# A change to a kernel

A Trainium2 kernel in raw Bass. Each change is traced through the code before it is run; then its result is given, and at the end why.

## The inputs

From the reference program:

~~~python
D_MODEL = 2048
BATCH = 1
SEQ = 256
DEPTH = 1
DEC_BATCH = 8
DEC_SEQ = 4
PAST_LEN = 256
PAGE_SIZE = 128
HEAD_DIM = 128
N_HEADS = D_MODEL // HEAD_DIM
H_A = N_HEADS // 2
H_M = N_HEADS - H_A
W_A = H_A * HEAD_DIM
W_M = H_M * HEAD_DIM
MIX_WIDTH = W_A + W_M
QK_M = 2 * W_M
N_IN = 3 * W_A + H_A + QK_M + 2 * W_M + 2 * H_M
D_FF = 128 * ((8 * D_MODEL // 3 + 127) // 128)
CONV_W = 4
MLSTM_CHUNK = 64
Q_BLOCK = 128
EPS = 1e-6
ATTN_SCALE = HEAD_DIM ** -0.5
kernel_name = 'fox_mlstm_parallel_heads_macaron_step'
~~~

The reference program's inputs, by name, type and shape:

~~~text
x_prompt: float32 [1, 256, 2048]
x_sample: float32 [8, 4, 2048]
cache_k: float32 [1, 20, 128, 8, 128]
cache_v: float32 [1, 20, 128, 8, 128]
cache_logf: float32 [1, 20, 128, 8]
state_conv: float32 [1, 8, 3, 2048]
state_C: float32 [1, 8, 8, 128, 128]
state_n: float32 [1, 8, 8, 128]
state_m: float32 [1, 8, 8]
page_table: int32 [8, 2]
g_ffn1: float32 [1, 2048]
w1_gate: float32 [1, 2048, 5504]
w1_up: float32 [1, 2048, 5504]
w1_down: float32 [1, 5504, 2048]
g_mix: float32 [1, 2048]
w_in: float32 [1, 2048, 7192]
b_fox_f: float32 [1, 8]
b_m_i: float32 [1, 8]
b_m_f: float32 [1, 8]
conv_w: float32 [1, 4, 2048]
conv_b: float32 [1, 2048]
g_q: float32 [1, 128]
g_k: float32 [1, 128]
g_out_a: float32 [1, 8, 128]
g_out_m: float32 [1, 8, 128]
w_out: float32 [1, 2048, 2048]
g_ffn2: float32 [1, 2048]
w2_gate: float32 [1, 2048, 5504]
w2_up: float32 [1, 2048, 5504]
w2_down: float32 [1, 5504, 2048]
~~~

## The kernel

This version passes the check below. Parts that the changes do not touch are left out, as marked.

~~~python
from contextlib import ExitStack
import concourse.bass as bass
from concourse import mybir
from concourse.alu_op_type import AluOpType as ALU
F32 = mybir.dt.float32
F32R = mybir.dt.float32r
I32 = mybir.dt.int32
ACT = mybir.ActivationFunctionType
AX = mybir.AxisListType
P = 128
D = 2048
KD = D // P
TP = 256
NB = 8
TS = 4
SM = NB * TS
T = TP + SM
H = 8
HD = 128
NPG = 2
CHUNK = 23
CW = 4
QK = 2 * H * HD
EPS = 1e-6
SCALE = float(HD) ** -0.5
BIG = 1.0e30
N_IN = 7192
COL_F_A = 3 * H * HD
COL_M = COL_F_A + H
COL_I_M = N_IN - 2 * H
UW = 1024
SLOTS = 4
NBANK = 8
EXT = CW - 1 + TP
EXTS = CW - 1 + TS
EXTW = EXT + NB * EXTS
TT = [(0, P), (1, P), (2, SM)]
class Group:
    def __init__(self, turn, index, nk, real, tiles):
        self.turn, self.index, self.real, self.tiles = turn, index, real, tiles
        self.turns = nk // SLOTS
        self.width = P * len(tiles)
# ... lines 43 to 56 left out
def build(nc, A, O):
# ... lines 58 to 60 left out
    def sem(name):
        if name not in sems:
            sems[name] = ctx.enter_context(nc.semaphore(name))
        return sems[name]
    def area(side):
        scope = ExitStack()
        return scope, lambda name, shape, dt=F32: scope.enter_context(nc.sbuf_tensor(name, shape, dt, side=side))
    def twin(side, alloc, name, shape):
        scope, s_ = area(side)
        with scope:
            rounded = s_(name + "_r", shape, F32R)
        return alloc(name, shape), rounded
    ctx.enter_context(nc.allow_non_contiguous_dma(reason="a few small transposed state vectors"))
    keep, t_ = area("left")
    ctx.enter_context(keep)
    ident, ones = t_("ident", [P, P]), t_("ones", [P, P])
    upper = t_("upper", [P, P])
    neg_upper, neg_ones = t_("neg_upper", [P, P]), t_("neg_ones", [P, P])
# ... lines 79 to 91 left out
    G = t_("G", [P, 3, 3 * H])
    LF = t_("LF", [P, 3, 2 * H])
    pages_sb = t_("pages_sb", [1, NB * NPG], I32)
    X = t_("X", [P, KD, T])
# ... lines 96 to 106 left out
    ps = ctx.enter_context(nc.psum_tensor("ps", [P, NBANK, 512], F32))
    V_FFN, V_MIX, V_CB, V_CW, V_GQ, V_GK, V_GA, V_GM = (0, 32), 16, 48, 64, 128, 129, 130, 138
# ... lines 109 to 112 left out
    def operand_memory(name):
        scope, r_ = area("right")
        with scope:
            return r_(name + "_hi", [P, KD, T], F32R), r_(name + "_lo", [P, KD, T], F32R)
# ... lines 117 to 121 left out
    C = r_("C", [P, 2, NB, HD])
# ... lines 123 to 128 left out
    def swiglu_memory(n):
        scope, l_ = area("left")
        with scope:
            x = x0 if n == 0 else (l_("x1_hi", [P, KD, T], F32R), l_("x1_lo", [P, KD, T], F32R))
            return dict(x=x, hid=(l_(f"hid_hi{n}", [P, CHUNK, T], F32R), l_(f"hid_lo{n}", [P, CHUNK, T], F32R)),
                        gate=l_(f"gate{n}", [P, 4, T]), up=l_(f"up{n}", [P, 4, T]))
    mem = [swiglu_memory(0)]
    scope_mixer, m_ = area("left")
    with scope_mixer:
        ya = m_("ya", [P, H, T])
        scope, l_ = area("left")
        with scope:
# ... lines 141 to 162 left out
            VRING = len(v_page)
# ... lines 164 to 193 left out
    bank_done, banks_free = sem("bank_done"), sem("banks_free")
    small_loaded, pool_const = sem("small_loaded"), sem("pool_const")
    out_stored = sem("out_stored")
    G_A, G_M, G_O = groups["in_a"].index, groups["in_m"].index, groups["out"].index
    def wait_bank(eng, g, turn, gi, b):
        n = len(g.tiles)
        if b < n - 1:
            eng.wait_ge(bank_done, gi * (NBANK - 1) + (b + 1 if b < n - 2 else NBANK - 1))
        else:
            eng.wait_ge(w_used, (turn + g.turns) * 2 + 2)
    X_OP = (mem[0]["x"], (xm_hi, xm_lo), mem[1]["x"])
# ... lines 205 to 212 left out
    def tiles_of(w):
        return w[0].rearrange("(k p) n -> k p n", p=P)
# ... lines 215 to 218 left out
        def load_turn(turn, slots, parts, fresh=False):
            for s in slots:
                if not fresh:
                    sp.wait_ge(w_hi_ready, turn * SLOTS + (s + 1 - SLOTS))
                    sp.wait_ge(w_lo_ready, turn * SLOTS + (s + 1 - SLOTS))
                for c, src in parts(s):
                    sp.dma_start(w_raw[:, s, c:c + src.shape[-1]], src).then_inc(w_loaded[s], 32 // len(parts(s)))
        def load_group(g, turn, unit_src, start=0):
            whole = g.real // SLOTS
            with sp.Fori(start, whole) as kt:
                load_turn(turn + kt, range(SLOTS), lambda s: unit_src(kt * SLOTS + s))
            if whole < g.turns:
                load_turn(turn + whole, range(SLOTS), lambda s: unit_src(min(whole * SLOTS + s, g.real - 1)))
        def load_swiglu(n):
            def gate_up(col, w):
                return lambda k: [(0, wg[n][k, :, bass.ds(col, w)]), (w, wu[n][k, :, bass.ds(col, w)])]
            def down(k0, col):
                return lambda k: [(0, wd[n][k + k0, :, bass.ds(col, UW)])]
# ... lines 237 to 256 left out
        def columns(w, col, n):
            return lambda k: [(0, w[k, :, bass.ds(col, n)])]
# ... lines 259 to 273 left out
        def load_page(cache, p, dst, loaded):
            pid = sp.value_load(pages_sb[0:1, p:p + 1], min_val=0, max_val=cache.shape[1] - 1)
            sp.dma_start(dst, cache[0][bass.ds(pid, 1), :, :, :].rearrange("a s h d -> (a s) (h d)")).then_inc(
                loaded, 16)
        def load_first_pages():
            sp.wait_ge(small_loaded, 16 * 16)
            sp.wait_ge(banks_free, NBANK + G_A * NBANK)
            for p in range(3):
                load_page(A["cache_k"], p, page[:, p, :], sem(f"page_loaded{p}"))
# ... lines 283 to 298 left out
            def load_state(h):
                sp.dma_start(C[:, h % 2, :, :], A["state_C"][0, :, h, :, :].rearrange("b d e -> d b e")).then_inc(
                    sem(f"C_loaded{h % 2}"), 16)
# ... lines 302 to 319 left out
    SUM_QK, SUM_Y = 0, 16
    @block.gpsimd
    def _(pool):
        nc.gpsimd.memset(ones[:, :], 1.0).then_inc(pool_const, 1)
        nc.gpsimd.memset(ident[:, :], 0.0).then_inc(pool_const, 1)
        pool.wait_ge(pool_const, 2)
        nc.gpsimd.affine_select(out=upper[:, :], in_=ones[:, :], compare_op=ALU.is_ge, fill=0.0, base=0,
                                pattern=[[1, P]], channel_multiplier=-1)
        nc.gpsimd.affine_select(out=lower[:, :], in_=ones[:, :], compare_op=ALU.is_ge, fill=0.0, base=0,
                                pattern=[[-1, P]], channel_multiplier=1)
        nc.gpsimd.affine_select(out=block4[:, :].rearrange("p (b t) -> p b t", t=TS),
                                in_=ones[0:SM, 0:SM].rearrange("p (b t) -> p b t", t=TS), compare_op=ALU.is_ge,
                                fill=0.0, base=0, pattern=[[-TS, NB], [0, TS]], channel_multiplier=1)
        nc.gpsimd.affine_select(out=ident[:, :], in_=ident[:, :], compare_op=ALU.not_equal, fill=1.0, base=0,
                                pattern=[[-1, P]], channel_multiplier=1).then_inc(pool_const, 1)
        pool.wait_ge(pool_const, 3)
        nc.gpsimd.affine_select(out=block4[:, :].rearrange("p (b t) -> p b t", t=TS),
                                in_=block4[:, :].rearrange("p (b t) -> p b t", t=TS), compare_op=ALU.is_ge,
                                fill=0.0, base=TS - 1, pattern=[[TS, NB], [0, TS]],
                                channel_multiplier=-1).then_inc(pool_const, 1)
        def small(dst, src):
            pool.dma_start(dst, src).then_inc(small_loaded, 16)
# ... lines 342 to 356 left out
        def store(dst, src):
            pool.dma_start(dst, src).then_inc(out_stored, 16)
# ... lines 359 to 426 left out
    NGRP = {"c": 1, "a": 5, "b": 5}
    EARLY = KD // 2
    @block.scalar
    def _(act):
        def split_hi(turn, slot, width):
            act.wait_ge(w_loaded[slot], turn * 32 + 32)
            if not (isinstance(turn, int) and turn == 0):
                act.wait_ge(w_used, turn * 2 + (slot // 2 + 1))
            nc.scalar.copy(w_hi[:, slot, 0:width], w_raw[:, slot, 0:width]).then_inc(w_hi_ready, 1)
        def split_turns(g, turn, n, after):
            with act.Fori(1, n) as kt:
                for s in range(SLOTS):
                    split_hi(turn + kt, s, g.width)
            split_pair(turn + n, 0, after)
        def split_pair(turn, s, width):
            split_hi(turn, s, width)
            split_hi(turn, s + 1, width)
        def split_groups(g, n, after, last=False):
            split_turns(g, g.turn, n * g.turns, after)
            if not last:
                split_pair(g.turn + n * g.turns, 2, after)
        def square(i, src):
            if i >= 4:
                act.wait_ge(sem("sum_done"), i - 3)
            nc.scalar.activation(sq_ring[i % 4], src, ACT.Square).then_inc(sem("sq_ready"), 1)
        def operand_hi(t, dst):
            act.wait_ge(sem("xn_tmp"), t + 1)
            nc.scalar.copy(dst[:, t, :], xt[:, t % 2, :]).then_inc(sem("xn_hi"), 1)
        def x_hi(i, t):
            x_final(act, i, t)
            gain = (V_FFN[0], V_MIX, V_FFN[1])[i] + t
            nc.scalar.activation(X_OP[i][0][:, t, :], X[:, t, :], ACT.Copy,
                                 scale=vecs[:, gain:gain + 1]).then_inc(sem("xn_hi"), 1)
        def x_square(i, t):
            x_final(act, i, t)
            if t >= 3:
                act.wait_ge(sem("x_added"), (KD - 1) * i + t - 2)
            elif i >= 1:
                act.wait_ge(sem("x_added"), (KD - 1) * i)
            nc.scalar.activation(x_acc if t == 0 else x_sq[t % 2], X[:, t, :], ACT.Square).then_inc(sem("x_squared"), 1)
        def sqrt(i, out, src):
            act.wait_ge(sem("mean_ready"), i + 1)
            nc.scalar.activation(out, src, ACT.Sqrt).then_inc(sem("sqrt_ready"), 1)
# ... lines 470 to 505 left out
                def silus(i):
                    for j in range(len(g.tiles) // 2):
                        act.wait_ge(sem("gate_scaled"), i * 4 + (t0 + j + 1))
                        nc.scalar.activation(gate[:, j, :], gate[:, j, :], ACT.Silu).then_inc(sem("silu_ready"), 1)
# ... lines 510 to 545 left out
        def head_square(j):
            square(SUM_QK + j, (qa if j < H else ka)[:, j % H, :])
        def natural_copy(dst, bank, i, made, name):
            t, half, n = i // 2, i % 2, TT[i // 2][1]
            act.wait_ge(sem(made), i + 1)
            nc.scalar.copy(dst[0:n, t, half * 512:half * 512 + 512], ps[0:n, bank, :]).then_inc(sem(name), 1)
        for i in range(1, 4):
            turn0 = g.turn + i * g.turns
# ... lines 554 to 588 left out
        def p_exp(h):
            act.wait_ge(sem("s_masked"), h + 1)
            b = h % 2
            for q, c0, c1 in ((0, 0, P), (1, P, 384)):
                nc.scalar.activation(Sm[:, b, c0:c1], Sm[:, b, c0:c1], ACT.Exp, bias=nmx[:, b, q:q + 1],
                                     accum_out=den[:, b, q:q + 1]).then_inc(sem("p_exp"), 1)
        def pt_copy(h):
            act.wait_ge(sem("pt_done"), h + 1)
            if h >= 2:
                act.wait_ge(sem("o_done"), h - 1)
            nc.scalar.copy(PT[:, h % 2, :], ps[:, 2 + h % 2, 0:384]).then_inc(sem("pt_ready"), 1)
        def keys_copy(p):
            act.wait_ge(sem("kpT_done"), 2 * p + 1)
            if p >= 2:
                act.wait_ge(sem("sT_done"), p - 1)
            nc.scalar.copy(kpT[:, p % 2, 0:512], ps[:, 5, :]).then_inc(sem("kpT_lo"), 1)
# ... lines 605 to 642 left out
        for b in range(2):
            act.wait_ge(sem("s_all_done"), b + 1)
            nc.scalar.copy(s_all[:, 4 * b:4 * b + 4, :, :], ps[:, 6 + b, 0:384].rearrange(
                "p (h r s) -> p h r s", h=4, r=3)).then_inc(sem("s_all_ready"), 1)
        act.wait_ge(sem("ws_logits"), 1)
        nc.scalar.activation(Ws[:, :, :], Ws[:, :, :], ACT.Exp).then_inc(sem("ws_exp"), 1)
# ... lines 649 to 684 left out
    def _(dve):
        chain = [0]
        def link(ins):
            chain[0] += 1
            ins.then_inc(sem("dve_chain"), 1)
            dve.wait_ge(sem("dve_chain"), chain[0])
        def split_lo(turn, slot, width):
            dve.wait_ge(w_hi_ready, turn * SLOTS + (slot + 1))
            nc.vector.tensor_tensor(w_lo[:, slot, 0:width], w_raw[:, slot, 0:width], w_hi[:, slot, 0:width].bitcast(F32),
                                    ALU.subtract).then_inc(w_lo_ready, 1)
        def split_turns(g, turn, n, after):
            with dve.Fori(1, n) as kt:
                for s in range(SLOTS):
                    split_lo(turn + kt, s, g.width)
            split_pair(turn + n, 0, after)
        def split_pair(turn, s, width):
            split_lo(turn, s, width)
            split_lo(turn, s + 1, width)
# ... lines 703 to 709 left out
        def head_norm(j, x, gain):
            dve.wait_ge(sem("spread_done"), j + 1)
            bank = j % 2 + (6 if j < 2 * H else 1)
            return lambda out: nc.vector.scalar_tensor_tensor(out, x, gain, ps[:, bank, 0:T], ALU.mult, ALU.mult)
        def parts(x, hi, lo):
            link(nc.vector.tensor_copy(hi, x))
            return nc.vector.tensor_tensor(lo, x, hi.bitcast(F32), ALU.subtract)
        def operand_lo(t, dst_hi, dst_lo):
            dve.wait_ge(sem("xn_hi"), 32 + t + 1)
            nc.vector.tensor_tensor(dst_lo[:, t, :], xt[:, t % 2, :], dst_hi[:, t, :].bitcast(F32),
                                    ALU.subtract).then_inc(sem("xn_ready"), 1)
        def x_lo(i, t):
            dve.wait_ge(sem("xn_hi"), (0, 16, 48)[i] + t + 1)
            gain = (V_FFN[0], V_MIX, V_FFN[1])[i] + t
            hi, lo = X_OP[i]
            nc.vector.scalar_tensor_tensor(lo[:, t, :], X[:, t, :], vecs[:, gain:gain + 1], hi[:, t, :].bitcast(F32),
                                           ALU.mult, ALU.subtract).then_inc(sem("xn_ready"), 1)
        def x_add(i, t):
            dve.wait_ge(sem("x_squared"), KD * i + t + 1)
            if t >= 2:
                dve.wait_ge(sem("x_added"), (KD - 1) * i + t - 1)
            if t >= 1:
                nc.vector.tensor_tensor(x_acc, x_acc, x_sq[t % 2], ALU.add).then_inc(sem("x_added"), 1)
# ... lines 733 to 769 left out
        def first_half(g, scale):
            split_turns(g, g.turn, g.turns, UW)
            residual(g, 0, scale)
            split_pair(g.turn + g.turns, 2, UW)
# ... lines 774 to 830 left out
        def residual(g, half, scale):
            for b in range(NBANK):
                wait_bank(dve, g, half * g.turns + g.turn, half + g.index, b)
                x = X[:, half * NBANK + b, :]
                nc.vector.scalar_tensor_tensor(x, ps[:, b, 0:T], scale, x, ALU.mult, ALU.add).then_inc(banks_free, 1)
# ... lines 836 to 838 left out
        nc.vector.memset(G[:, :, :], 0.0)
        dve.wait_ge(pool_const, 4)
        nc.vector.tensor_scalar(neg_upper[:, :], upper[:, :], -1.0, None, ALU.mult)
        for c in (0, 2 * P):
# ... lines 843 to 881 left out
        def gates_to_rows():
            dve.wait_ge(sem("gates_done"), 1)
            nc.vector.tensor_tensor(gates_row[:, :], ps[0:3 * H, 6, 0:T], rsx[0:3 * H, :], ALU.mult).then_inc(
                sem("gates_row_ready"), 1)
        def gates_biased():
            dve.wait_ge(sem("gates_t_done"), 1)
            nc.vector.tensor_tensor(G[:, 0:2, :], ps[:, 7, 0:48].rearrange("p (t g) -> p t g", t=2),
                                    b_gates[:, :].unsqueeze(1).to_broadcast([P, 2, 3 * H]), ALU.add)
            link(nc.vector.tensor_tensor(G[0:SM, 2, :], ps[0:SM, 7, 48:72], b_gates[0:SM, :], ALU.add))
            nc.vector.scalar_tensor_tensor(a, gf, -1.0, gf, ALU.mult, ALU.max).then_inc(sem("abs_ready"), 1)
# ... lines 892 to 898 left out
        def log1p_end():
            for c in range(15, 1, -2):
                link(nc.vector.scalar_tensor_tensor(a, a, 1.0 / c, z, ALU.add, ALU.mult))
            link(nc.vector.scalar_tensor_tensor(e, a, 1.0, e, ALU.add, ALU.mult))
            link(nc.vector.tensor_scalar(z, gf, 0.0, None, ALU.min))
            nc.vector.scalar_tensor_tensor(LF[:, :, :], e, -2.0, z, ALU.mult, ALU.add).then_inc(sem("lf_ready"), 1)
        def head_roots():
            dve.wait_ge(sem("sum_done"), SUM_QK + 2 * H)
            link(rsqrt_mean(2, root, rs[0:H, :, :], xt[0:H, :, :], ps[0:H, 6:8, 0:T], HD))
            parts(root, *root_parts).then_inc(sem("root_ready"), 1)
        def k_norm(h):
            head_norm(h, ka[:, h, :], vecs[:, V_GK:V_GK + 1])(ka[:, h, :]).then_inc(sem("qk_normed"), 1)
        def q_norm(h):
            head_norm(H + h, qa[:, h, :], gq_scaled[:, :])(qa[:, h, :]).then_inc(sem("qk_normed"), 1)
        def c_out():
            dve.wait_ge(sem("c_done"), 1)
            link(nc.vector.tensor_copy(neg_c[:, :], ps[0:H, 6, 0:TP]))
            parts(neg_c[:, :], *neg_c_parts).then_inc(sem("neg_c_ready"), 1)
        def in_a_out(i):
            for b in range(6):
                wait_bank(dve, g, g.turn + i * g.turns, g.index + i, b)
                dst, j = (qa, ka, ya)[(6 * i + b) // H], (6 * i + b) % H
                nc.vector.tensor_tensor(dst[:, j, :], ps[:, b, 0:T], rsx[:, :], ALU.mult).then_inc(
                    banks_free, 1 if b < 5 else 3)
# ... lines 923 to 970 left out
        def o_copy(h):
            dve.wait_ge(sem("o_done"), h + 1)
            nc.vector.tensor_copy(ya[:, h, 0:TP], ps[:, 4, 0:TP]).then_inc(sem("ya_ready"), 1)
        def keys_copy(p):
            dve.wait_ge(sem("kpT_done"), 2 * p + 2)
            if p >= 2:
                dve.wait_ge(sem("sT_done"), p - 1)
            nc.vector.tensor_copy(kpT[:, p % 2, 512:1024], ps[:, 7, :]).then_inc(sem("kpT_hi"), 1)
# ... lines 979 to 1091 left out
                    nc.vector.tensor_tensor(ext[:, j, CW - 1:EXT], ps[:, b, 0:TP], rsx[:, 0:TP], ALU.mult)
                    nc.vector.tensor_tensor(
                        ext[:, j, EXT:EXTW].rearrange("p (b r) -> p b r", r=EXTS)[:, :, CW - 1:EXTS],
                        ps[:, b, TP:T].rearrange("p (b t) -> p b t", t=TS),
                        rsx[:, TP:T].rearrange("p (b t) -> p b t", t=TS), ALU.mult).then_inc(banks_free, 1)
                else:
                    nc.vector.tensor_tensor((vm if i == 2 else om)[:, b, :], ps[:, b, 0:T], rsx[:, :],
                                            ALU.mult).then_inc(banks_free, 1)
            split_pair(g.turn + (i + 1) * g.turns, 2, UW)
            if i < 2:
                dve.wait_ge(banks_free, NBANK + (g.index + i + 1) * NBANK)
                x = ext[:, i * H:(i + 1) * H, :]
                nc.vector.tensor_copy(conv_last[:, i * H:(i + 1) * H, 0:3], x[:, :, EXT - 3:EXT]).then_inc(sem("conv_last"), 1)
                nc.vector.tensor_copy(conv_last[:, i * H:(i + 1) * H, 3:27].rearrange("p j (b r) -> p j b r", r=3),
                                      x[:, :, EXT:EXTW].rearrange("p j (b r) -> p j b r", r=EXTS)[:, :, :, TS:EXTS]
                                      ).then_inc(sem("conv_last"), 1)
        nc.vector.memset(vmn[:, 0:2, :, HD:HD + 1], 1.0).then_inc(sem("vmn_ones"), 1)
        for i in range(6):
            t, half, n = i // 2, i % 2, TT[i // 2][1]
            dve.wait_ge(sem("vmT_done"), i + 1)
            nc.vector.tensor_copy(vmn[0:n, t, 4 * half:4 * half + 4, 0:HD],
                                  ps[0:n, i, :].rearrange("p (h d) -> p h d", h=4)).then_inc(sem("vmn_ready"), 1)
        for b in range(4):
            dve.wait_ge(sem("conv_rows_done"), b + 1)
            nc.vector.tensor_copy(conv_rows[:, b * 512:(b + 1) * 512], ps[0:27, 2 + b, :]).then_inc(sem("conv_rows_ready"), 1)
        dve.wait_ge(sem("nat_done"), 1)
        nc.vector.tensor_copy(nat[:, :, :], ps[:, 1, 0:48].rearrange("p (a h) -> p a h", h=H)).then_inc(sem("nat_ready"), 1)
        dve.wait_ge(sem("s_all_ready"), 2)
        link(nc.vector.tensor_tensor(Ws[:, :, :], s_all[0:SM, :, 1, :], mask4_t[:, :].unsqueeze(1).to_broadcast([SM, H, SM]), ALU.add))
        nc.vector.tensor_tensor(Ws[:, :, :], Ws[:, :, :], nat[0:SM, 2, :].unsqueeze(2).to_broadcast([SM, H, SM]),
                                ALU.add).then_inc(sem("ws_logits"), 1)
        link(nc.vector.tensor_tensor(qw[:, :, :], ext[:, 0:H, TP:T], s_all[:, :, 0, :], ALU.mult))
        nc.vector.tensor_tensor(qn[:, :, :].rearrange("p h (b t) -> p h b t", t=TS),
                                qw[:, :, :].rearrange("p h (b t) -> p h b t", t=TS),
                                n0T[:, :].rearrange("p (b h) -> p h b", h=H).unsqueeze(3).to_broadcast([P, H, NB, TS]),
                                ALU.mult).then_inc(sem("qn_ready"), 1)
        dve.wait_ge(sem("ws_exp"), 1)
        dve.wait_ge(sem("ws_scores"), 1)
        nc.vector.tensor_tensor(Ws[:, :, :], Ws[:, :, :], ps[0:SM, 0, 0:256].rearrange("p (h s) -> p h s", h=H),
                                ALU.mult).then_inc(sem("ws_ready"), 1)
        def queries_by_sequence(h):
            if h == 1:
                dve.wait_ge(sem("dn_summed"), 1)
            if h >= 2:
                dve.wait_ge(sem("qC_done"), h - 1)
            nc.vector.tensor_tensor(
                qw_apart[h % 2][:, :, :].rearrange("p b (g t) -> p b g t", g=NB),
                qw[:, h, :].rearrange("p (g t) -> p g t", g=NB).unsqueeze(1).to_broadcast([P, NB, NB, TS]),
                one_hot[:, :, :].unsqueeze(3).to_broadcast([P, NB, NB, TS]), ALU.mult).then_inc(sem("qw_apart"), 1)
        queries_by_sequence(0)
        for h in range(H):
            b = h % 2
            dve.wait_ge(sem("sm_done"), h + 1)
            nc.vector.tensor_tensor(Wt[:, b, :], ps[:, 1, 0:384], mask_t[:, :], ALU.add).then_inc(sem("e_logits"), 1)
            if h + 1 < H:
                queries_by_sequence(h + 1)
            dve.wait_ge(sem("e_exp"), 2 * (h + 1))
            nc.vector.tensor_tensor(Wt[:, b, :], Wt[:, b, :], ps[:, 0, 0:384], ALU.mult).then_inc(sem("w_ready"), 1)
            dve.wait_ge(sem("C_decayed"), h + 1)
            dve.wait_ge(sem("dC_done"), 2 * (h + 1))
            for c in range(2):
                x = C[:, b, 4 * c:4 * c + 4, :]
                nc.vector.tensor_tensor(x, x, ps[:, 3 + c, :].rearrange("p (b e) -> p b e", b=4), ALU.add).then_inc(sem("C_new"), 1)
            dve.wait_ge(sem("qC_rows"), h + 1)
            nc.vector.tensor_copy(n_new[:, 0, h:h + 1], ps[:, 7, HD:HD + 1])
            w_last = s_all[:, h, 0, :].rearrange("p (b t) -> p b t", t=TS)[:, :, TS - 1]
            link(nc.vector.tensor_tensor(n_new[:, 1:1 + NB, h], w_last, n0T[:, h:NB * H:H], ALU.mult))
            nc.vector.tensor_tensor(n_new[:, 1:1 + NB, h], n_new[:, 1:1 + NB, h], ps[:, 7, 256:256 + NB],
                                    ALU.add).then_inc(sem("n_new_ready"), 1)
            dve.wait_ge(sem("num_done"), h + 1)
            dve.wait_ge(sem("em_ready"), h + 1)
            link(nc.vector.scalar_tensor_tensor(dn[:, b, :], ps[:, 2, TP:512], -1.0, em_all[:, b, :], ALU.mult, ALU.max))
            link(nc.vector.tensor_tensor(dn[:, b, :], ps[:, 2, TP:512], dn[:, b, :], ALU.max))
            link(nc.vector.reciprocal(dn[:, b, :], dn[:, b, :]))
            nc.vector.tensor_tensor(vm[:, h, 0:TP], ps[:, 2, 0:TP], dn[:, b, :], ALU.mult).then_inc(sem("h_ready"), 1)
        dve.wait_ge(sem("qC_added"), H)
        dn_s, den_s = dn[:, 0, :].rearrange("p (h s) -> p h s", h=H), ps[:, 5, 256:512].rearrange("p (h s) -> p h s", h=H)
        link(nc.vector.scalar_tensor_tensor(dn_s, den_s, -1.0, s_all[:, :, 2, :], ALU.mult, ALU.max))
        link(nc.vector.tensor_tensor(dn_s, den_s, dn_s, ALU.max))
        link(nc.vector.reciprocal(dn[:, 0, :], dn[:, 0, :]))
        nc.vector.tensor_tensor(vm[:, :, TP:T], ps[:, 5, 0:256].rearrange("p (h s) -> p h s", h=H),
                                dn[:, 0, :].rearrange("p (h s) -> p h s", h=H), ALU.mult).then_inc(sem("h_ready"), 1)
        dve.wait_ge(sem("nT_done"), 1)
        nc.vector.tensor_copy(n_rows[:, 0, :], ps[0:NB * H, 0, 0:HD]).then_inc(sem("n_rows_ready"), 1)
        nc.vector.tensor_copy(n_rows[0:H, 1, :], ps[0:H, 0, HD:2 * HD]).then_inc(sem("n_rows_ready"), 1)
        for kind in ("C_stored", "Cp_stored"):
            for b in range(2):
                dve.wait_ge(sem(f"{kind}{b}"), 16 * (H // 2))
        dve.wait_ge(sem("sum_done"), SUM_Y + 2 * H)
        link(rsqrt_mean(3, root, rs[0:H, :, :], xt[0:H, :, :], ps[0:H, 1:3, 0:T], HD))
        parts(root, *root_parts).then_inc(sem("root_ready"), 1)
        for j in range(KD + 1):
            if j < KD:
                if j >= 2:
                    dve.wait_ge(sem("xn_ready"), 32 + j - 1)
                src = (ya if j < H else vm)[:, j % H, :]
                gain = vecs[:, (V_GA if j < H else V_GM) + j % H:(V_GA if j < H else V_GM) + j % H + 1]
                if j >= H:
                    dve.wait_ge(sem("gated"), j - H + 1)
                ins = head_norm(2 * H + j, src, gain)(xt[:, j % 2, :])
                ins.then_inc(sem("xn_tmp"), 1)
            if j >= 1:
                operand_lo(j - 1, y_hi, y_lo)
        first_half(groups["out"], 1.0)
        last_half(2, groups["out"], 1.0, groups["gu1c"].width)
        dve.wait_ge(out_stored, 12 * 16)
        swiglu(1)
        for i in range(12):
            if i % 2 == 1:
                dve.wait_ge(sem("y_rows_done"), i + 1)
                t, n = TT[i // 4]
                nc.vector.tensor_copy(y_rows[0:n, t, (i % 4) * 512:(i % 4 + 1) * 512], ps[0:n, i % 4, :]).then_inc(sem("y_rows_ready_v"), 1)
    @block.tensor
    def _(pe):
        mm, tr = nc.tensor.matmul, nc.tensor.transpose
        def turn_products(g, turn0, gi, kt, x_hi, x_lo, first, last, x_ready, between=None):
            for pair in range(2):
                slots = [s for s in (2 * pair, 2 * pair + 1) if not (last and 0 < g.real % SLOTS <= s)]
                pe.wait_ge(w_lo_ready, (turn0 + kt) * SLOTS + (2 * pair + 2))
                pe.wait_ge(x_ready[0], kt * SLOTS + (x_ready[1] + slots[-1] + 1))
                for b, c in enumerate(g.tiles):
                    if first and pair == 0:
                        pe.wait_ge(banks_free, gi * NBANK + (b + 1))
                    out = ps[:, b, 0:T]
                    for s in slots:
                        hi, lo, k = w_hi[:, s, c:c + P], w_lo[:, s, c:c + P], kt * SLOTS + s
                        mm(out, hi, x_hi[:, k, :], start=first and pair == 0 and s == slots[0], stop=False)
                        mm(out, hi, x_lo[:, k, :], start=False, stop=False)
                        ins = mm(out, lo, x_hi[:, k, :], start=False, stop=last and pair == 1 and s == slots[-1])
                    if b == len(g.tiles) - 1:
                        ins.then_inc(w_used, 1)
                    elif last and pair == 1:
                        ins.then_inc(bank_done, 1 if b < len(g.tiles) - 2 else NBANK + 1 - len(g.tiles))
                    if between:
                        between(2 * kt + pair, b)
        def group_products(g, i, x_hi, x_lo, x_ready):
            turn0, gi = i * g.turns + g.turn, i + g.index
            turn_products(g, turn0, gi, 0, x_hi, x_lo, True, False, x_ready)
            with pe.Fori(1, g.turns - 1) as kt:
                turn_products(g, turn0, gi, kt, x_hi, x_lo, False, False, x_ready)
            turn_products(g, turn0, gi, g.turns - 1, x_hi, x_lo, False, True, x_ready)
        def first_group(i, g, x_hi, x_lo, x_ready):
            turn_products(g, g.turn, g.index, 0, x_hi, x_lo, True, False, x_ready)
            with pe.Fori(1, g.turns - 1) as kt:
                turn_products(g, g.turn, g.index, kt, x_hi, x_lo, False, False, x_ready)
            if i == 0:
                pe.wait_ge(small_loaded, 16 * 16)
                tr(ps[:, 6, 0:P], vec_rows[:, 0, :], ident[:, :])
                tr(ps[:, 6, P:P + 18], vec_rows[0:18, 1, :], ident[0:18, 0:18]).then_inc(sem("vecT_done"), 1)
            pe.wait_ge(banks_free, NBANK + g.index * NBANK)
            pe.wait_ge(sem("x_added"), (KD - 1) * (i + 1))
            mm(ps[:, 7, 0:T], ones[:, :], x_acc, start=True, stop=True).then_inc(sem("x_summed"), 1)
            turn_products(g, g.turn, g.index, g.turns - 1, x_hi, x_lo, False, True, x_ready)
        def groups_products(g, count, x_hi, x_lo, x_ready):
            if count == 1:
                group_products(g, 0, x_hi, x_lo, x_ready)
            else:
                with pe.Fori(0, count) as i:
                    group_products(g, i, x_hi, x_lo, x_ready)
        def sums(i, bank, stop_start):
            pe.wait_ge(sem("sq_ready"), i + 1)
            mm(ps[:, bank, 0:T], ones[:, :], sq_ring[i % 4], start=stop_start[0],
               stop=stop_start[1]).then_inc(sem("sum_done"), 1)
        def spread_row(out, h, parts, start=True):
            mm(out, sel[:, h, :], parts[0], start=start, stop=False)
            return mm(out, sel[:, h, :], parts[1], start=False, stop=True)
        def head_sums(i0, bank, heads):
            for j in heads:
                pe.wait_ge(sem("sq_ready"), i0 + j + 1)
                mm(ps[0:H, bank + j // H, 0:T], one_hot[:, j % H, :], sq_ring[(i0 + j) % 4], start=j % H == 0,
                   stop=j % H == H - 1).then_inc(sem("sum_done"), 1)
        def head_spread(bank, used, used0, n):
            pe.wait_ge(sem("root_ready"), n + 1)
            for j in range(2 * H):
                if j >= 2:
                    pe.wait_ge(sem(used), used0 + j - 1)
                spread_row(ps[:, bank + j % 2, 0:T], j % H, [x[:, j // H, :] for x in root_parts]).then_inc(
                    sem("spread_done"), 1)
        def swiglu(n):
            x, hid = mem[n]["x"], mem[n]["hid"]
            xr, hr = (sem("xn_ready"), 48 * n), sem("hid_ready")
            first_group(2 * n, groups[f"gu{n}c"], *x, xr)
            groups_products(groups[f"gu{n}a"], 5, *x, xr)
            groups_products(groups[f"down{n}a"], 2, *hid, (hr, 43 * n))
            groups_products(groups[f"gu{n}b"], 5, *x, xr)
            groups_products(groups[f"down{n}b"], 2, *hid, (hr, 43 * n + CHUNK))
        pe.wait_ge(pool_const, 4)
        pe.wait_ge(sem("g1_loaded"), 16)
        tr(ps[:, 0, 0:KD], g1_rows[:, :], ident[0:KD, 0:KD]).then_inc(sem("g1T_done"), 1)
        for t in range(KD):
            pe.wait_ge(sem(f"x_loaded{t // 8}"), 48)
            if t >= 7:
                pe.wait_ge(sem("xT_copied"), t - 6)
            for r, n in TT:
                ins = tr(ps[:, 1 + t % 7, r * P:r * P + n], x_rows[0:n, r, t * P:(t + 1) * P], ident[0:n, 0:n])
                if t == 0 and r == 0:
                    ins.then_inc(w_used, 2)
            ins.then_inc(sem("xT_done"), 1)
        swiglu(0)
        g = groups["in_a"]
        xr = (sem("xn_ready"), 16)
        first_group(1, g, xm_hi, xm_lo, xr)
        lf = lambda t, kind, n=P: LF[0:n, t, kind * H:(kind + 1) * H]
        def gates():
            pe.wait_ge(sem("w_gates_split"), 1)
            for k in range(KD):
                out = ps[0:3 * H, 6, 0:T]
                mm(out, w_gates_hi[:, k, :], xm_hi[:, k, :], start=k == 0, stop=False)
                mm(out, w_gates_hi[:, k, :], xm_lo[:, k, :], start=False, stop=False)
                ins = mm(out, w_gates_lo[:, k, :], xm_hi[:, k, :], start=False, stop=k == KD - 1)
            ins.then_inc(sem("gates_done"), 1)
        def gates_to_columns():
            pe.wait_ge(sem("gates_row_ready"), 1)
            for t, n in TT:
                ins = tr(ps[0:n, 7, t * 3 * H:(t + 1) * 3 * H], gates_row[:, t * P:t * P + n], ident[0:3 * H, 0:3 * H])
            ins.then_inc(sem("gates_t_done"), 1)
        def k_spread(h):
            if h == 0:
                pe.wait_ge(sem("root_ready"), 1)
            if h >= 2:
                pe.wait_ge(sem("qk_normed"), h - 1)
            spread_row(ps[:, 6 + h % 2, 0:T], h, [x[:, 1, :] for x in root_parts]).then_inc(sem("spread_done"), 1)
        def q_spread(h):
            pe.wait_ge(sem("qk_normed"), H + h - 1)
            if 4 <= h < 6:
                pe.wait_ge(sem("kn_ready"), h + 1)
            spread_row(ps[:, 6 + h % 2, 0:T], h, [x[:, 0, :] for x in root_parts]).then_inc(sem("spread_done"), 1)
        def k_natural(i):
            (t, n), half = TT[i // 2], i % 2
            if i < 2:
                pe.wait_ge(sem("qk_normed"), H + 3 + i)
            else:
                pe.wait_ge(sem("kn_ready"), i - 1)
            for j in range(4):
                ins = tr(ps[0:n, 6 + i % 2, j * P:(j + 1) * P], ka[:, 4 * half + j, t * P:t * P + n], ident[:, :])
            ins.then_inc(sem("kT_done"), 1)
        def c_sums():
            pe.wait_ge(sem("qk_normed"), 2 * H - 1)
            mm(ps[0:H, 6, 0:P], lf(0, 0), neg_upper[:, :], start=True, stop=True)
            mm(ps[0:H, 6, P:TP], lf(0, 0), neg_ones[:, :], start=True, stop=False)
            mm(ps[0:H, 6, P:TP], lf(1, 0), neg_upper[:, :], start=False, stop=True).then_inc(sem("c_done"), 1)
        def beside_g1(step, b):
            if step == 1 and b == 5:
                gates()
            if step == 2 and b == 5:
                gates_to_columns()
            if step >= 5 and b == 5:
                head_sums(SUM_QK, 6, range(2 * step - 10, 2 * step - 8))
        def beside_g2(step, b):
            if step == 0 and b == 5:
                pe.wait_ge(sem("lf_ready"), 1)
            if 2 <= step <= 4 and b == 5:
                head_sums(SUM_QK, 6, range(2 * step + 2, 2 * step + 4))
        def beside_g3(step, b):
            if step == 0 and b == 5:
                head_sums(SUM_QK, 6, range(12, 2 * H))
            if step == 3:
                k_spread(b)
            if step == 4 and b < 2:
                k_spread(6 + b)
            if step == 4 and b >= 2:
                q_spread(b - 2)
            if step == 5:
                k_natural(b)
            if step == 6 and b < 4:
                q_spread(4 + b)
            if step == 6 and b == 4:
                c_sums()
        for i, beside in ((1, beside_g1), (2, beside_g2), (3, beside_g3)):
            for kt in range(g.turns):
                turn_products(g, g.turn + i * g.turns, g.index + i, kt, xm_hi, xm_lo, kt == 0, kt == g.turns - 1, xr, beside)
        pe.wait_ge(banks_free, NBANK + G_M * NBANK)
        def natural(src, bank0, made, read=None):
            for i in range(6):
                (t, n), half = TT[i // 2], i % 2
                if read:
                    pe.wait_ge(sem(read), i + 1)
                for j in range(4):
                    ins = tr(ps[0:n, bank0 + i, j * P:(j + 1) * P], src(4 * half + j, t * P, n), ident[:, :])
                ins.then_inc(sem(made), 1)
        pe.wait_ge(sem("neg_c_ready"), 1)
        natural(lambda h, c, n: ya[:, h, c:c + n], 2, "vT_done")
        pe.wait_ge(sem("vn_ready"), 6)
        def scores(h):
            if h >= 2:
                pe.wait_ge(sem("s_masked"), h - 1)
            for q, c0, c1 in ((0, 0, P), (1, P, 384)):
                out, n = ps[:, h % 2, c0:c1], c1 - c0
                mm(out, qa[:, h, q * P:(q + 1) * P], ka[:, h, 0:n], start=True, stop=False)
                ins = spread_row(out, h, [x[:, 0:n] for x in neg_c_parts], start=False)
            ins.then_inc(sem("s_done"), 1)
        def probs_t(h):
            pe.wait_ge(sem("p_ready"), h + 1)
            if h >= 2:
                pe.wait_ge(sem("pt_ready"), h - 1)
            for c in range(3):
                ins = tr(ps[:, 2 + h % 2, c * P:(c + 1) * P], Sm[:, h % 2, c * P:(c + 1) * P], ident[:, :])
            ins.then_inc(sem("pt_done"), 1)
        def values(h):
            pe.wait_ge(sem("pt_ready"), h + 1)
            if h >= 1:
                pe.wait_ge(sem("ya_ready"), h)
            mm(ps[:, 4, 0:TP], vn[:, 0, h * HD:(h + 1) * HD], PT[:, h % 2, 0:TP], start=True, stop=True)
            mm(ps[:, 4, P:TP], vn[:, 1, h * HD:(h + 1) * HD], PT[:, h % 2, TP:384], start=False, stop=True,
               skip_group_check=True).then_inc(sem("o_done"), 1)
        def keys_t(p):
            pe.wait_ge(sem(f"page_loaded{p % 3}"), 16 * (p // 3 + 1))
            if p >= 1:
                pe.wait_ge(sem("kpT_lo"), p)
                pe.wait_ge(sem("kpT_hi"), p)
            for half in range(2):
                for i in range(4):
                    c = (4 * half + i) * HD
                    ins = tr(ps[:, 5 + 2 * half, i * P:(i + 1) * P], page[:, p % 3, c:c + HD], ident[:, :])
                ins.then_inc(sem("kpT_done"), 1)
        def page_scores(p):
            b, c = p // NPG, p % NPG
            pe.wait_ge(sem("kpT_lo"), p + 1)
            pe.wait_ge(sem("kpT_hi"), p + 1)
            pe.wait_ge(sem("qz_ready"), b + 1)
            for h in range(H):
                r, col = h % 4 * SM, h // 4 * 256 + c * P
                ins = mm(ps[r:r + SM, 6, col:col + P], qz[:, b % 2, h * SM:(h + 1) * SM],
                         kpT[:, p % 2, h * HD:(h + 1) * HD], start=p == 0 and h < 4,
                         stop=True, skip_group_check=True)
            ins.then_inc(sem("sT_done"), 1)
        scores(0)
        for h in range(H):
            keys_t(2 * h)
            if h + 1 < H:
                scores(h + 1)
            page_scores(2 * h)
            probs_t(h)
            keys_t(2 * h + 1)
            if h >= 1:
                values(h - 1)
            page_scores(2 * h + 1)
        values(H - 1)
        for h in range(H):
            r = h % 4 * SM
            ins = mm(ps[r:r + SM, 5, h // 4 * SM:(h // 4 + 1) * SM], qa[:, h, TP:T], ka[:, h, TP:T], start=h < 4,
                     stop=True, skip_group_check=True)
        ins.then_inc(sem("sT_done"), 1)
        pe.wait_ge(sem("nl_ready"), 1)
        add = dict(start=False, stop=True, skip_group_check=True)
        for g2 in range(2):
            r = slice(g2 * P, (g2 + 1) * P)
            o0, o1 = ps[:, 6, g2 * 256:g2 * 256 + P], ps[:, 6, g2 * 256 + P:(g2 + 1) * 256]
            mm(o0, nl_past[:, 0, r], upper[:, :], **add)
            mm(o1, nl_past[:, 0, r], ones[:, :], **add)
            mm(o1, nl_past[:, 1, r], upper[:, :], **add)
        for g2 in range(2):
            r = slice(g2 * P, (g2 + 1) * P)
            o2 = ps[:, 5, g2 * SM:(g2 + 1) * SM]
            mm(o2, nl_past[:, 0, r], ones[:, 0:SM], **add)
            mm(o2, nl_past[:, 1, r], ones[:, 0:SM], **add)
            mm(o2, nl_new[:, r], upper4[:, :], **add)
            ins = mm(o2, spread[:, :], mask4_q[:, :], **add)
        ins.then_inc(sem("sample_logits"), 1)
        for g2 in range(2):
            pe.wait_ge(sem("sample_p"), g2 + 1)
            tr(ps[:, 0, g2 * P:(g2 + 1) * P], Ps[:, g2, 0:P], ident[:, :])
            tr(ps[:, 0, 256 + g2 * P:256 + (g2 + 1) * P], Ps[:, g2, P:2 * P], ident[:, :])
            ins = tr(ps[0:SM, 1, g2 * P:(g2 + 1) * P], Ps[:, g2, 2 * P:T], ident[:, :])
        ins.then_inc(sem("sample_pT"), 1)
        pe.wait_ge(sem("sample_pT_ready"), 2)
        for h in range(H):
            r = h % 4 * SM
            mm(ps[r:r + SM, 2, h // 4 * HD:(h // 4 + 1) * HD], PTn[:, h * SM:(h + 1) * SM],
               vn[0:SM, 2, h * HD:(h + 1) * HD], start=h < 4, stop=True, skip_group_check=True)
        for p in range(NB * NPG):
            pe.wait_ge(sem(f"v_loaded{p % VRING}"), 16 * (p // VRING + 1))
            pe.wait_ge(sem("pz_ready"), p + 1)
            for h in range(H):
                r = h % 4 * SM
                ins = mm(ps[r:r + SM, 2, h // 4 * HD:(h // 4 + 1) * HD], pz[:, p % 4, h * SM:(h + 1) * SM],
                         v_page[p % VRING][:, h * HD:(h + 1) * HD], **add)
            ins.then_inc(sem("sample_pv"), 1)
        pe.wait_ge(sem("out_rows_ready"), 1)
        for g2 in range(2):
            ins = tr(ps[:, 1, g2 * P:(g2 + 1) * P], out_rows[:, g2 * HD:(g2 + 1) * HD], ident[:, :])
        ins.then_inc(sem("sample_oT"), 1)
        gi_ = lambda t, n=P: G[0:n, t, 2 * H:3 * H]
        for bank, up, one, up4 in ((3, neg_upper, neg_ones, neg_upper4), (4, upper, ones, upper4)):
            for t in range(2):
                o = ps[0:H, bank, t * P:(t + 1) * P]
                if bank == 3:
                    mm(o, gi_(t), ident[:, :], start=True, stop=False)
                if t == 1:
                    mm(o, lf(0, 1), one[:, :], start=bank == 4, stop=False)
                mm(o, lf(t, 1), up[:, :], start=bank == 4 and t == 0, stop=True)
            o = ps[0:H, bank, TP:T]
            if bank == 3:
                mm(o, gi_(2, SM), ident[0:SM, 0:SM], start=True, stop=False)
            mm(o, lf(2, 1, SM), up4[:, :], start=bank == 4, stop=True).then_inc(sem("rows_done"), 1)
        pe.wait_ge(sem("state_loaded"), 3 * 16)
        tr(ps[:, 0, 0:NB * H], n_rows[:, 0, :], ident[0:NB * H, 0:NB * H]).then_inc(sem("edges_done"), 1)
        for j in range(2 * H):
            ins = tr(ps[:, 5, j * 24:(j + 1) * 24], conv_rows[0:24, j * P:(j + 1) * P], ident[0:24, 0:24])
        ins.then_inc(sem("edges_done"), 1)
        pe.wait_ge(sem("ext_edges"), 2)
        pe.wait_ge(sem("ya_ready"), H + 1)
        groups_products(groups["in_m"], 4, xm_hi, xm_lo, (sem("xn_ready"), 16))
        pe.wait_ge(banks_free, NBANK + G_O * NBANK)
        pe.wait_ge(sem("s_rows_ready"), 1)
        for b in range(2):
            for j in range(4):
                ins = mm(ps[:, 6 + b, j * 96:(j + 1) * 96], sel[:, 4 * b + j, :].bitcast(F32), s_rows[:, :, :], start=True, stop=True)
            ins.then_inc(sem("s_all_done"), 1)
        natural(lambda h, c, n: vm[:, h, c:c + n], 0, "vmT_done")
        pe.wait_ge(sem("km_ready"), H)
        natural(lambda h, c, n: ext[:, H + h, c:c + n], 0, "kmT_done", "vmn_ready")
        pe.wait_ge(sem("kmn_ready"), 6)
        for j in range(2 * H):
            ins = tr(ps[0:27, 2 + j // 4, (j % 4) * P:(j % 4 + 1) * P], conv_last[:, j, :], ident[:, :])
            if j % 4 == 3:
                ins.then_inc(sem("conv_rows_done"), 1)
        pe.wait_ge(sem("rows_exp"), 3)
        for a, row in enumerate((r_row, ws_row)):
            for t, n in TT:
                ins = tr(ps[0:n, 1, (3 * a + t) * H:(3 * a + t + 1) * H], row[:, t * P:t * P + n], ident[0:H, 0:H])
        ins.then_inc(sem("nat_done"), 1)
        for h in range(H):
            ins = mm(ps[0:SM, 0, h * SM:(h + 1) * SM], ext[:, H + h, TP:T], ext[:, h, TP:T], start=True, stop=True)
        ins.then_inc(sem("ws_scores"), 1)
        pe.wait_ge(sem("conv_rows_ready"), 4)
        pe.wait_ge(sem("qn_ready"), 1)
        pe.wait_ge(sem("ws_ready"), 1)
        add = dict(start=False, skip_group_check=True)
        mm(ps[:, 5, 256:512], ones[:, :], qn[:, :, :], start=True, stop=True)
        mm(ps[:, 5, 256:512], ones[0:SM, :], Ws[:, :, :], stop=True, **add).then_inc(sem("dn_summed"), 1)
        for h in range(H):
            mm(ps[:, 5, h * SM:(h + 1) * SM], vmn[0:SM, 2, h, 0:HD], Ws[:, h, :], stop=True, **add)
        pe.wait_ge(sem("nat_ready"), 1)
        pe.wait_ge(sem("s_all_ready"), 2)
        pe.wait_ge(sem("rows_split"), 1)
        def add_qC(h):
            pe.wait_ge(sem("qC_rows"), h + 1)
            mm(ps[:, 5, h * SM:(h + 1) * SM], n_rows[0:SM, h % 2, :], ident[0:SM, 0:SM], stop=True,
               **add).then_inc(sem("qC_added"), 1)
        for h in range(H):
            hd = slice(h * HD, (h + 1) * HD)
            k_, q_ = ext[:, H + h, :], ext[:, h, :]
            if h >= 1:
                pe.wait_ge(sem("w_ready"), h)
            mm(ps[:, 0, 0:TP], k_[:, 0:P], q_[:, 0:TP], start=True, stop=True)
            mm(ps[:, 0, TP:384], k_[:, P:TP], q_[:, P:TP], start=True, stop=True)
            spread_row(ps[:, 1, 0:TP], h, [x[:, 0:TP] for x in nR_parts])
            spread_row(ps[:, 1, TP:384], h, [x[:, P:TP] for x in nR_parts]).then_inc(sem("sm_done"), 1)
            if h >= 1:
                pe.wait_ge(sem("em_ready"), h)
            spread_row(ps[:, 6, 0:TP], h, [x[:, 0:TP] for x in em_parts]).then_inc(sem("em_done"), 1)
            if h >= 1:
                add_qC(h - 1)
            if h == 0:
                pe.wait_ge(sem("kw_ready"), 3)
            pe.wait_ge(sem("v_seq_ready"), h + 1)
            if h == 0:
                pe.wait_ge(sem("vmn_ones"), 1)
            if h >= 1:
                pe.wait_ge(sem("C_new"), 2 * h)
            for c in range(2):
                mm(ps[:, 3 + c, :], kmn[0:SM, 2, hd], v_seq[:, 4 * c:4 * c + 4, :], start=True,
                   stop=True).then_inc(sem("dC_done"), 1)
            pe.wait_ge(sem(f"C_loaded{h % 2}"), 16 * (h // 2 + 1))
            pe.wait_ge(sem("qw_apart"), h + 1)
            if h >= 1:
                pe.wait_ge(sem("Cp_ready"), h)
                pe.wait_ge(sem("n_new_ready"), h)
            for b in range(NB):
                ins = mm(ps[0:SM, 7, TP + NB:TP + NB + HD], qw_apart[h % 2][:, b, :], C[:, h % 2, b, :], start=b == 0, stop=b == NB - 1)
            ins.then_inc(sem("qC_done"), 1)
            mm(ps[:, 7, 0:HD + 1], kmn[:, 0, hd], vmn[:, 0, h, :], start=True, stop=False)
            mm(ps[:, 7, 0:HD + 1], kmn[:, 1, hd], vmn[:, 1, h, :], start=False, stop=True)
            mm(ps[:, 7, 256:256 + NB], kmn[0:SM, 2, hd], block4[:, 0:SM:TS], start=True, stop=True).then_inc(
                sem("Cp_done"), 1)
            pe.wait_ge(sem("w_ready"), h + 1)
            if h >= 1:
                pe.wait_ge(sem("h_ready"), h)
            W = Wt[:, h % 2, :]
            mm(ps[:, 2, 0:TP], vmn[:, 0, h, 0:HD], W[:, 0:TP], start=True, stop=True)
            mm(ps[:, 2, P:TP], vmn[:, 1, h, 0:HD], W[:, TP:384], stop=True, **add)
            mm(ps[:, 2, TP:512], ones[:, :], W[:, 0:TP], stop=True, **add)
            mm(ps[:, 2, TP + P:512], ones[:, :], W[:, TP:384], stop=True, **add).then_inc(sem("num_done"), 1)
        add_qC(H - 1)
        pe.wait_ge(sem("n_new_ready"), H)
        tr(ps[0:NB * H, 0, 0:HD], n_new[:, 1:1 + NB, :].rearrange("p b h -> p (b h)"), ident[:, :])
        tr(ps[0:H, 0, HD:2 * HD], n_new[:, 0, :], ident[:, :]).then_inc(sem("nT_done"), 1)
        head_sums(SUM_Y, 1, range(0, H))
        pe.wait_ge(sem("h_ready"), H + 1)
        head_sums(SUM_Y, 1, range(H, 2 * H))
        head_spread(1, "xn_tmp", 0, 1)
        pe.wait_ge(sem("xn_tmp"), KD)
        pe.wait_ge(sem("n_rows_ready"), 2)
        groups_products(groups["out"], 2, y_hi, y_lo, (sem("xn_ready"), 32))
        swiglu(1)
        pe.wait_ge(banks_free, NBANK + n_groups * NBANK)
        for i in range(12):
            t, n = TT[i // 4]
            if i >= 4:
                pe.wait_ge(sem("y_rows_ready" if i % 2 == 0 else "y_rows_ready_v"), (i - 4) // 2 + 1)
            for j in range(4):
                ins = tr(ps[0:n, i % 4, j * P:(j + 1) * P], X[:, (i % 4) * 4 + j, t * P:t * P + n], ident[:, :])
            ins.then_inc(sem("y_rows_done"), 1)
    ctx.close()
_OUTS = [("y_prompt", (1, TP, D)), ("y_sample", (NB, TS, D)), ("k_prompt", (1, 1, TP, H, HD)),
         ("v_prompt", (1, 1, TP, H, HD)), ("logf_prompt", (1, 1, TP, H)), ("conv_prompt", (1, 1, CW - 1, QK)),
         ("C_prompt", (1, 1, H, HD, HD)), ("n_prompt", (1, 1, H, HD)), ("m_prompt", (1, 1, H)),
         ("k_sample", (1, NB, TS, H, HD)), ("v_sample", (1, NB, TS, H, HD)), ("logf_sample", (1, NB, TS, H)),
         ("conv_sample", (1, NB, CW - 1, QK)), ("C_sample", (1, NB, H, HD, HD)), ("n_sample", (1, NB, H, HD)),
         ("m_sample", (1, NB, H))]
def kernel(**inputs):
    import numpy as _np
    import concourse.bacc as _bacc
    from concourse.bass_utils import run_bass_kernel_spmd as _run
    nc = _bacc.Bacc("TRN2", target_bir_lowering=False, num_devices=1)
    arrays, A, O = {}, {}, {}
    for name, value in inputs.items():
        a = _np.ascontiguousarray(value)
        arrays[f"in_{name}"] = a
        A[name] = nc.dram_tensor(f"in_{name}", a.shape, mybir.dt.from_np(a.dtype), kind="ExternalInput").ap()
    for name, shape in _OUTS:
        O[name] = nc.dram_tensor(f"out_{name}", shape, F32, kind="ExternalOutput").ap()
    build(nc, A, O)
    r = _run(nc, [arrays], core_ids=[0])
    return tuple(r.results[0][f"out_{name}"] for name, _ in _OUTS)
~~~

## The check

Each version is built for the chip and then run in the instruction-level simulator with its race detector on. The run must end, and the outputs must be finite and agree with the reference within bounds. A version can fail by a data race, a semaphore race, a deadlock, NaN or inf, wrong values, a read of memory that it has not written, or a refusal by the build. The simulator fills memory that was never written with NaN and refuses most reads of bytes that still belong to an earlier tile.

## Change 1, to the kernel above

~~~diff
--- before.py
+++ after.py
@@ -1204,6 +1204,9 @@
     @block.tensor
     def _(pe):
         mm, tr = nc.tensor.matmul, nc.tensor.transpose
+        def keep_busy(bank, n):
+            for _ in range(n):
+                mm(ps[:, bank, 0:P], ones[:, :], ones[:, :], start=True, stop=True)
         def turn_products(g, turn0, gi, kt, x_hi, x_lo, first, last, x_ready, between=None):
             for pair in range(2):
                 slots = [s for s in (2 * pair, 2 * pair + 1) if not (last and 0 < g.real % SLOTS <= s)]
@@ -1275,13 +1278,17 @@
             groups_products(groups[f"down{n}a"], 2, *hid, (hr, 43 * n))
             groups_products(groups[f"gu{n}b"], 5, *x, xr)
             groups_products(groups[f"down{n}b"], 2, *hid, (hr, 43 * n + CHUNK))
+        pe.wait_ge(pool_const, 1)
+        keep_busy(7, 12)
         pe.wait_ge(pool_const, 4)
         pe.wait_ge(sem("g1_loaded"), 16)
         tr(ps[:, 0, 0:KD], g1_rows[:, :], ident[0:KD, 0:KD]).then_inc(sem("g1T_done"), 1)
+        keep_busy(7, 32)
         for t in range(KD):
             pe.wait_ge(sem(f"x_loaded{t // 8}"), 48)
             if t >= 7:
                 pe.wait_ge(sem("xT_copied"), t - 6)
+                keep_busy(0, 1)
             for r, n in TT:
                 ins = tr(ps[:, 1 + t % 7, r * P:r * P + n], x_rows[0:n, r, t * P:(t + 1) * P], ident[0:n, 0:n])
                 if t == 0 and r == 0:
@@ -1448,6 +1455,7 @@
             mm(o2, nl_new[:, r], upper4[:, :], **add)
             ins = mm(o2, spread[:, :], mask4_q[:, :], **add)
         ins.then_inc(sem("sample_logits"), 1)
+        keep_busy(3, 24)
         for g2 in range(2):
             pe.wait_ge(sem("sample_p"), g2 + 1)
             tr(ps[:, 0, g2 * P:(g2 + 1) * P], Ps[:, g2, 0:P], ident[:, :])
@@ -1467,6 +1475,7 @@
                 ins = mm(ps[r:r + SM, 2, h // 4 * HD:(h // 4 + 1) * HD], pz[:, p % 4, h * SM:(h + 1) * SM],
                          v_page[p % VRING][:, h * HD:(h + 1) * HD], **add)
             ins.then_inc(sem("sample_pv"), 1)
+            keep_busy(3, 2)
         pe.wait_ge(sem("out_rows_ready"), 1)
         for g2 in range(2):
             ins = tr(ps[:, 1, g2 * P:(g2 + 1) * P], out_rows[:, g2 * HD:(g2 + 1) * HD], ident[:, :])
@@ -1489,6 +1498,7 @@
         for j in range(2 * H):
             ins = tr(ps[:, 5, j * 24:(j + 1) * 24], conv_rows[0:24, j * P:(j + 1) * P], ident[0:24, 0:24])
         ins.then_inc(sem("edges_done"), 1)
+        keep_busy(2, 32)
         pe.wait_ge(sem("ext_edges"), 2)
         pe.wait_ge(sem("ya_ready"), H + 1)
         groups_products(groups["in_m"], 4, xm_hi, xm_lo, (sem("xn_ready"), 16))
@@ -1514,6 +1524,8 @@
         for h in range(H):
             ins = mm(ps[0:SM, 0, h * SM:(h + 1) * SM], ext[:, H + h, TP:T], ext[:, h, TP:T], start=True, stop=True)
         ins.then_inc(sem("ws_scores"), 1)
+        pe.wait_ge(sem("s_all_ready"), 2)
+        keep_busy(7, 48)
         pe.wait_ge(sem("conv_rows_ready"), 4)
         pe.wait_ge(sem("qn_ready"), 1)
         pe.wait_ge(sem("ws_ready"), 1)
@@ -1580,6 +1592,7 @@
         head_sums(SUM_Y, 1, range(0, H))
         pe.wait_ge(sem("h_ready"), H + 1)
         head_sums(SUM_Y, 1, range(H, 2 * H))
+        keep_busy(7, 64)
         head_spread(1, "xn_tmp", 0, 1)
         pe.wait_ge(sem("xn_tmp"), KD)
         pe.wait_ge(sem("n_rows_ready"), 2)
~~~

### Trace

1. The hunks, in order.
 - `keep_busy(bank, n)`: n fp32 matmuls `ones` x `ones` into `ps[:, bank, 0:P]`, `start=True, stop=True`, with no increment.
 - Prologue: `pe.wait_ge(pool_const, 1)`, then 12 on bank 7; after `g1T_done`, 32 on bank 7.
 - x-transpose loop: one on bank 0 for each t from 7 to 15, after the `xT_copied` wait.
 - After `sample_logits`: 24 on bank 3.
 - In the `for p` loop of sample values: 2 on bank 3 per trip.
 - After the second `edges_done`: 32 on bank 2.
 - After `ws_scores`: a wait `s_all_ready >= 2`, then 48 on bank 7.
 - Before `head_spread(1, ...)`: 64 on bank 7.

2. Is the matmul legal? `ones` is `[P, P]` F32 in SBUF, and both operands read all of it. The output is 128 fp32 columns, 512 bytes of a 2 KiB bank. The existing `mm(ps[:, 7, 0:T], ones[:, :], x_acc, ...)` has the same types and a wider output. By the Trainium skill's page on PSUM, `start` clears written-bits, not data, over the whole bank in the quadrants written, so each site must have no open accumulation in its bank; and there must be no unread result in the columns that it overwrites. Matmuls complete in program order, so, writes from different row tiles apart, overwriting earlier PE results is ordered on PE itself; readers on other engines are what matters here.

3. Does `pool_const >= 1` mean that `ones` is written? Pool issues `memset(ones...)` with +1 and `memset(ident...)` with +1, with no wait between. Could the ident increment come first? The Trainium skill's GPSIMD page says that each core starts instruction N+1 after finishing its share of N, and an instruction completes when all eight cores are done. The second memset therefore cannot complete before the first. Value 1 is the ones memset, and later values 2, 3 and 4 also satisfy the wait truthfully. The printed lines write `ones` once; the affine_selects only read it.

4. Bank 7 in the prologue. The 12 and the 32 matmuls precede every x transpose on PE. The first transpose into bank 7 is t = 6 (1 + 6 % 7). No engine has a result to read in bank 7 before that transpose's `xT_done`. The g1 transpose is in bank 0, so its reader uses another bank. Nothing meets here.

5. Bank 0 in the x loop. At t = 7 the wait is `xT_copied >= 1`, at t = 8 it is 2, at t = 15 it is 9. The transposes themselves use banks 1 to 7: t = 7 bank 1, t = 15 bank 2. The only earlier content of bank 0 is `tr(ps[:, 0, 0:KD], g1_rows...)`, signalled by `g1T_done`. Has its reader finished when `xT_copied` reaches 1? The reader and the copier of x lie in lines left out. PE issues g1's transpose before any x transpose, so a reader that takes them in that order on one engine is ordered by the first `xT_copied`. The printed text cannot settle this entirely, and it is kept as a residual doubt. Afterwards `turn_products` waits `banks_free >= 1` for bank 0 and starts with `start=True`.

6. Bank 3 after `sample_logits`. The last earlier use is `probs_t(7)`, bank 2 + 7 % 2 = 3. Its reader is ACT's `pt_copy(7)`, which increments `pt_ready` to 8. `values(7)` waits `pt_ready >= 8` on PE well before the new lines. The logits being read by other engines at this time are in banks 5 and 6, not 3.

7. Bank 3 in the p loop, p = 0, 7, 15. The accumulation that spans these trips is in bank 2 with `start=False`; a clear of bank 3 does not touch bank 2's bits. The probability transposes sit in banks 0 and 1. The next real use of bank 3 is `mm(o, gi_(t), ident[:, :], start=True...)`, which overwrites.

8. Bank 2 after `edges_done`. It held the sample outputs, accumulated until `sample_pv` reaches 16. PE then waits `out_rows_ready >= 1` and transposes both halves of `out_rows`. Those rows are the sample values taken from bank 2, so both halves had to be formed by that wait. The copying lines are left out, but the transposes already need the complete result. Row sums use banks 3 and 4, edges use 0 and 5, and `sample_oT` uses 1. The later in_m products begin bank 2 with `start=True`.

9. Bank 7 after `ws_scores`. Its last content is `s_all` with b = 1: `ps[:, 6 + b, ...]`. ACT's printed copy of b = 1 reads bank 7 and raises `s_all_ready` to 2, exactly the new wait. Natural transposes occupied banks 0 to 5, conv rows 2 to 5, `nat` 1 and `ws_scores` 0. Can the wait hang? ACT needs `s_all_done` 1 and 2, both already issued by PE. PE's following wait on `ws_ready` already depends on `s_all_ready` through DVE's `dve.wait_ge(sem("s_all_ready"), 2)`, so no new cycle is added.

10. Bank 7 before `head_spread`, the most crowded case. At h = 7 the bank holds three results. DVE's `n_new` reads are closed by `pe.wait_ge(sem("n_new_ready"), H)`. The qC block is closed by `add_qC(7)`, which waits `qC_rows >= 8`. The third is the Cp block, columns 0 to 127; PE's loop waits only up to `Cp_ready >= 7`. Is the eighth copy still reading?

11. Following that copy. The printed DVE loop contains no Cp copy, and Pool and DMA cannot reach PSUM, so it belongs to ACT. DVE reads `ps[:, 7, HD:HD + 1]`, which the Cp matmuls write, after waiting only on `qC_rows`, so ACT must have taken `Cp_done` before that increment. In addition, `head_sums(SUM_Y, 1, range(H, 2 * H))` waits `sq_ready` up to 32, and these squares are ACT instructions. Square 20 waits `sum_done >= 17`, which PE produces only after `n_new_ready` 8. The last squares therefore stand in ACT's queue behind its `qC_rows` work for h = 7, and ACT is strict FIFO. A Cp copy in its head loop is complete by `sq_ready` 32. Its exact line is left out (the head loop); the printed dependencies point to a closed read.

12. Does this last site disturb neighbours? `head_sums` holds results in banks 1 and 2, `n_rows` come from bank 0, and the 64 matmuls touch only bank 7. `head_spread(1, ...)` uses banks 1 and 2. The out groups start bank 7 with `start=True` after their `banks_free` wait. No semaphore count changes anywhere, since `keep_busy` increments nothing.

13. Weighing. The most exposed new accesses are bank 7 before `head_spread`, closed by the `sq_ready` waits in `head_sums` together with `n_new_ready` and `qC_rows`, and bank 0 in the x loop, resting on `xT_copied`. If either unseen copy were placed otherwise, a PSUM data race would come first. No certain fault emerges; the forecast is that the version passes.

Verdict before the run: it passes the check (chance of passing: 85 in 100).

### Result

The version passed the check. It also gave the right result on a Trainium2 chip.

## Why change 1 passed

A near version failed with a data race:

~~~text
PsumBankConflict: PSUM bank conflict (core 0): PE WRITE(ps) and the earlier Activation READ(ps) both use PSUM bank 7, partitions 0-31, and nothing orders them: the earlier instruction is Activation instruction #630 and engine PE is only synchronized with Activation instructions through #628.
Prior Instruction I-3328 : ACT TensorCopy wait:S[s_all_done]>=2 out=[dt.float32@s_all_set+384:[[768, 128], [1, 384]]] in=[dt.float32@ps_set+3584:[[4096, 128], [1, 384]]]  update:S[s_all_ready]++1
[cut]
~~~

From that version to this one:

~~~diff
--- before.py
+++ after.py
@@ -1525,4 +1525,5 @@
             ins = mm(ps[0:SM, 0, h * SM:(h + 1) * SM], ext[:, H + h, TP:T], ext[:, h, TP:T], start=True, stop=True)
         ins.then_inc(sem("ws_scores"), 1)
+        pe.wait_ge(sem("s_all_ready"), 2)
         keep_busy(7, 48)
         pe.wait_ge(sem("conv_rows_ready"), 4)
~~~

The place that could most easily break is `keep_busy(7, 48)` after `ws_scores`. Bank 7 then still holds the second `s_all` block: PE writes `ps[:, 6 + b, ...]` for b = 1, and ACT copies it out with `nc.scalar.copy(s_all[:, 4 * b:4 * b + 4, :, :], ps[:, 6 + b, 0:384]...)`, raising `s_all_ready` to 2. The added `pe.wait_ge(sem("s_all_ready"), 2)` makes PE wait for that copy before it writes the bank again.

The near version differs by that one line. Its message names the pair: a PE write and the ACT TensorCopy that waits `s_all_done` >= 2 and updates `s_all_ready`, in bank 7, partitions 0-31, with PE synchronized with ACT only through #628. The printed `pe.wait_ge(sem("s_all_ready"), 2)` of the passing kernel stands after the `dn_summed` and `Ws` products. That was early enough there because no printed PE line before it writes bank 7 after the `s_all` products; `keep_busy` moved the first such write ahead of it.

The rule is that two engines touching one PSUM bank and quadrant must be ordered. It comes from the message and from the Trainium skill's page on PSUM, which says that the chip raises an error and does not stall.

The trace in hindsight. The forecast was right. Step 9 decided it: it paired the bank 7 writes with ACT's copy for b = 1 and with the new wait at 2, the pair of the near version's message. No step's conclusion is found false, but step 11 says too much in "after waiting only on `qC_rows`": earlier in the same trip DVE also waits on `C_decayed`, whose producer is not printed, so it is not proved that ACT took `Cp_done` before it raised `qC_rows`. Step 5 left open the reader of `g1T_done` in bank 0, and steps 10 and 11 inferred an unprinted copy of the Cp block from bank 7; step 8 reasoned past the unprinted copy out of bank 2. The pass, with the race detector on, settles for the simulator that these accesses are ordered, without showing the lines that do it. The right result on the chip is reported separately.

To carry over. When filler matmuls are added to a PSUM bank, find the last access to that bank by each other engine and check that PE has waited on that access's own increment, or on one that can only come after it, before the first filler, since a wait further down comes too late.
